# A change to a kernel

A Trainium2 kernel in Tile for eight cores. Each change is traced through the code before it is run; then its result is given, and at the end why.

## The inputs

From the reference program:

~~~python
D_MODEL = 1024
BATCH = 1
SEQ = 512
DEPTH = 1
ATTN_HEADS = 8
ATTN_HEAD_DIM = 64
ATTN_WIDTH = ATTN_HEADS * ATTN_HEAD_DIM
KV_LATENT = 128
IDX_HEADS = 8
IDX_HEAD_DIM = 64
TOPK_MAX = 256
Q_BLOCK = 128
POOL_WINDOWS = (2, 4, 8, 16)
POOL_GROUP = 128
POOL_WIDTH = len(POOL_WINDOWS) * POOL_GROUP
N_EXPERTS = 32
TOP_K_EXPERTS = 4
D_FF = 1024
SWIGLU_LIMIT = 7.0
SWIGLU_ALPHA = 1.702
MOE_BLOCK = 128
DEEPNORM_ALPHA = (2.0 * DEPTH) ** 0.25
DEEPNORM_BETA = (8.0 * DEPTH) ** -0.25
LN_EPS = 1e-5
N_MOD = 6
IN_SIZES = (ATTN_WIDTH, KV_LATENT, IDX_HEADS * IDX_HEAD_DIM, IDX_HEAD_DIM, IDX_HEADS, POOL_WIDTH, 2 * D_MODEL)
IN_COLS = sum(IN_SIZES)
kernel_name = 'hybrid_dsa_pool_moe_deepnorm_block'
_drawn_inputs = setup_float32
def setup_float32(seed: int = 0) -> dict:
    key = jax.random.key(0)
    ks = jax.random.split(key, 24)
    f32 = jnp.float32
    L, D, E, F, R = DEPTH, D_MODEL, N_EXPERTS, D_FF, KV_LATENT
    nrm = lambda k, shape, s: jax.random.normal(k, shape, f32) * s
    return {
        'x': nrm(ks[0], (BATCH, SEQ, D), 1.0),
        'c': nrm(ks[1], (BATCH, D), 1.0),
        'w_ada': nrm(ks[2], (L, D, N_MOD * D), 0.5 * D ** -0.5),
        'b_ada': nrm(ks[3], (L, N_MOD * D), 0.01),
        'w_in': nrm(ks[4], (L, D, IN_COLS), D ** -0.5),
        'kv_norm_g': 1.0 + nrm(ks[5], (L, R), 0.02),
        'w_uk': nrm(ks[6], (L, R, ATTN_HEADS, ATTN_HEAD_DIM), R ** -0.5),
        'w_uv': nrm(ks[7], (L, R, ATTN_HEADS, ATTN_HEAD_DIM), R ** -0.5),
        'w_pool_group': nrm(ks[8], (L, len(POOL_WINDOWS), POOL_GROUP, POOL_GROUP), POOL_GROUP ** -0.5),
        'pool_scale': 1.0 + nrm(ks[9], (L, POOL_WIDTH), 0.02),
        'w_branch_attn': nrm(ks[10], (L, ATTN_WIDTH, D), ATTN_WIDTH ** -0.5),
        'w_branch_pool': nrm(ks[11], (L, POOL_WIDTH, D), POOL_WIDTH ** -0.5),
        'w_out': nrm(ks[12], (L, D, D), D ** -0.5 * DEEPNORM_BETA),
        'ln1_g': 1.0 + nrm(ks[13], (L, D), 0.02),
        'ln1_b': nrm(ks[14], (L, D), 0.02),
        'w_router': nrm(ks[15], (L, D, E), D ** -0.5),
        'b_router': nrm(ks[16], (L, E), 0.01),
        'w_gate_up': nrm(ks[17], (L, E, D, 2 * F), D ** -0.5),
        'b_gate_up': nrm(ks[18], (L, E, 2 * F), 0.01),
        'w_down': nrm(ks[19], (L, E, F, D), F ** -0.5 * DEEPNORM_BETA),
        'b_down': nrm(ks[20], (L, E, D), 0.01),
        'ln2_g': 1.0 + nrm(ks[21], (L, D), 0.02),
        'ln2_b': nrm(ks[22], (L, D), 0.02),
    }
def setup_float32(seed=0):
    import zlib
    import numpy as np
    out = dict(_drawn_inputs(seed))
    spreads = {}
    factors = {'b_ada': 5.966,
     'kv_norm_g': 34.57,
     'pool_scale': 119.619,
     'b_router': 22.889,
     'b_gate_up': 55.741,
     'b_down': 39.512,
     'ln2_g': 21.023,
     'ln2_b': 21.408}
    for name, (base, spread) in spreads.items():
        noise = np.random.default_rng([zlib.crc32(name.encode()), seed]).standard_normal(out[name].shape)
        drawn = base * np.exp(spread * noise) if base else spread * noise
        out[name] = __import__('jax').numpy.asarray(drawn.astype(out[name].dtype))
    for name, factor in factors.items():
        out[name] = (out[name] * factor).astype(out[name].dtype)
    return out
def setup_inputs():
    return {k: jnp.asarray(v).astype(jnp.bfloat16) for k, v in setup_float32(0).items()}
~~~

## The kernel

This version passes the check below. Parts that the changes do not touch are left out, as marked.

~~~python
from concourse import mybir
import concourse.bass as bass
from concourse.dve_ops import TENSOR_ADD_SAT, TENSOR_MUL_SAT
BF = mybir.dt.bfloat16
F32 = mybir.dt.float32
I32 = mybir.dt.int32
ALU = mybir.AluOpType
ACTF = mybir.ActivationFunctionType
GROUPS = [list(range(8))]
ALPHA = 2.0 ** 0.25
EPS = 1e-5
NEG = -1.0e30
CAP = 192
STEP = 208
REPL = -3.0e38
def input_shard_spec():
    A = ("core_a", "core_b", "hbm")
    return {
        "w_ada": (None, None, A),
        "w_gate_up": (None, A, None, None),
        "b_gate_up": (None, A, None),
        "w_down": (None, A, None, None),
    }
def kernel(tc, ins, outs):
    nc = tc.nc
    V, S, G, T, SP = nc.vector, nc.scalar, nc.gpsimd, nc.tensor, nc.sync
# ... lines 27 to 30 left out
    with es:
        P0 = es.enter_context(tc.sbuf_pool(name="p0", bufs=1))
        PS = es.enter_context(tc.psum_pool(name="ps", bufs=8))
        SA = es.enter_context(tc.sbuf_pool(name="sa", bufs=1))
        WT = es.enter_context(tc.sbuf_pool(name="wt", bufs=1))
        def wt(shape, dt, name, off, bufs=1, tag=None):
            return WT.tile(shape, dt, name=name, tag=tag or name, bufs=bufs, offset=int(off * 1024))
        def ps(shape, dt=F32):
            return PS.tile(shape, dt, name="ps", tag="ps")
        def bc(ap, n):
            return ap.unsqueeze(2).broadcast_to([ap.shape[0], ap.shape[1], n])
        wgu = [[None] * 4 for e in range(4)]
        wdn = [[None] * 2 for e in range(4)]
        def load_slot(e, pool, slot, off, parts, after=None, sfx="", halves=None):
            gv = ins["w_gate_up"][0, e].rearrange("(k p) f -> p k f", p=128)
            dv = ins["w_down"][0, e].rearrange("(k p) f -> p k f", p=128)
            for i in parts:
                if i < 4:
                    c, lst, src = (0, 2, 1, 3)[i], wgu[e], gv
                else:
                    c, lst, src = i - 4, wdn[e], dv
                src = src[:, :, 512 * c:512 * c + 512]
                if halves != (1,):
                    lst[c] = pool.tile([128, 8, 512], BF, name=f"w{slot}{i}{sfx}", tag=f"w{slot}{i}", bufs=1, offset=int((off + 8 * i) * 1024))
                t = lst[c]
                for h in halves or range(2):
                    load(t[:, 4 * h:4 * h + 4, :], src[:, 4 * h:4 * h + 4, :], after=after)
        def wcol(w, k, col):
            return w[col // 512][:, k, col % 512:col % 512 + 128]
        es1 = ExitStack()
        ST = es1.enter_context(tc.sbuf_pool(name="st", bufs=1))
        ET = mybir.EngineType
# ... lines 63 to 66 left out
        wu = wt([128, 8, 512], BF, "wu", 39.125)
# ... lines 68 to 77 left out
        cv = P0.tile([8, 128], BF, name="cv")
        vpa = P0.tile([48, 128], BF, name="vpa")
        vp = P0.tile([40, 128], BF, name="vp")
        brb = P0.tile([64, 32], BF, name="brb")
        wr = P0.tile([128, 8, 32], BF, name="wr")
        bgu = P0.tile([64, 128], BF, name="bgu")
        sync_dep = mybir.DependencyInfo(mybir.DependencyClass.Sync, mybir.DependencyReason.DATA)
        chain = []
        def load(out, in_, depth=3, after=None):
            d = SP.dma_start(out=out, in_=in_)
            if len(chain) >= depth:
                tc.add_manual_dep(d.ins, chain[-depth].ins.name, sync_dep, reason="bounds the DMA queue ahead of exchanges")
            if after is not None:
                tc.add_manual_dep(d.ins, after.ins.name, sync_dep, reason="keeps the queue free for an exchange")
            chain.append(d)
            return d
        win = ins["w_in"][0].rearrange("(k p) f -> p k f", p=128)
        wad = ins["w_ada"][0].rearrange("(k p) f -> p k f", p=128)
        xv = ins["x"][0].rearrange("(c p) f -> p c f", p=128)
        with tc.manual_schedule(engines={ET.PE, ET.DVE, ET.Activation, ET.Pool, ET.SP}):
# ... lines 98 to 103 left out
            dum = P0.tile([128, 1], F32, name="dum")
            V.memset(dum[:], 0.0)
            S.activation(dum[:], dum[:], ACTF.Tanh)
            ident = P0.tile([128, 128], BF, name="ident")
            G.memset(ident[:], 0.0)
            G.affine_select(ident[:], ident[:], [[-1, 128]], ALU.not_equal, 1.0, base=0, channel_multiplier=1)
            rci = ST.tile([128, 16], I32, name="rci")
            G.iota(rci[:], [[1, 16]], base=1, channel_multiplier=0)
            mall = P0.tile([128, 8, 6], F32, name="mall")
            x1cm = tc.collective(replica_groups=GROUPS, shared_outs=[mall[:]], sems=1)
            x1c = x1cm.__enter__()
            psc = ps([128, 8], BF)
            T.transpose(psc[:], cv[:], ident[0:8, 0:8])
            c32 = P0.tile([128, 8], F32, name="c32")
            V.tensor_copy(c32[:], psc[:])
            ct = P0.tile([128, 8], F32, name="ct")
# ... lines 120 to 122 left out
            chl = P0.tile([128, 8, 2], BF, name="chl")
            V.tensor_copy(chl[:, :, 0], c32[:])
            V.tensor_tensor(chl[:, :, 1], c32[:], chl[:, :, 0], op=ALU.subtract)
            ones = P0.tile([128, 128], BF, name="ones")
            V.memset(ones[:], 1.0)
            onemb = P0.tile([128, 128], BF, name="onemb")
            V.memset(onemb[:], 1.0 / 1024.0)
            ddt = P0.tile([128, 128], F32, name="ddt")
            V.memset(ddt[:], 0.0)
            epst = P0.tile([128, 1], F32, name="epst")
            V.memset(epst[:], EPS)
            hms = P0.tile([128, 8], F32, name="hms")
            V.memset(hms[:], 1.0)
            V.memset(hms[:, 0:1], 0.0)
            qib = ST.tile([128, 4, 2, 128], BF, name="qib")
            V.memset(qib[:], 0.0)
            qb = ST.tile([128, 4, 128], BF, name="qb", tag="qb")
            V.memset(qb[:], 0.0)
            cst = ST.tile([128, 960], BF, name="cst", tag="cst")
            V.memset(cst[:], 0.0)
            xT = ST.tile([128, 8, 528], BF, name="xT", tag="xT")
            V.memset(xT[:, :, 0:16], 0.0)
            tri = P0.tile([128, 128], BF, name="tri")
            V.memset(tri[:], 1.0)
            def warm0(n):
                pdm = ps([128, 512])
                for i in range(n):
                    T.matmul(pdm[:], ident[:], ident[:].unsqueeze(1).broadcast_to([128, 4, 128]), start=True, stop=True)
            hm = P0.tile([128, 1], F32, name="hm")
            V.tensor_copy(hm[:], hms[:, bass.ds(pid, 1)])
            nhm = P0.tile([128, 1], F32, name="nhm")
            V.tensor_scalar(nhm[:], hm[:], -1.0, 1.0, op0=ALU.mult, op1=ALU.add)
            rcf = ST.tile([128, 16], F32, name="rcf")
            V.tensor_copy(rcf[:], rci[:])
            rc = ST.tile([128, 4, 64], F32, name="rc")
            rcd = ST.tile([128, 4, 16], F32, name="rcd")
            for g, w in enumerate((2, 4, 8, 16)):
                V.memset(rc[:, g, :], 1.0 / w)
                V.tensor_scalar(rcd[:, g, :], rcf[:], float(w), float(w), op0=ALU.min, op1=ALU.subtract)
            for g, w in enumerate((2, 4, 8, 16)):
                V.tensor_scalar(rcd[:, g, :], rcd[:, g, :], nhm[:], float(w), op0=ALU.mult, op1=ALU.add)
            V.reciprocal(rc[:, :, 0:16], rcd[:])
            al = ST.tile([33, 4, 128], BF, name="al")
            for h in range(8):
                V.memset(al[:, h // 2, (h % 2) * 64:(h % 2) * 64 + 64], 2.0 ** -(h + 1))
            pva = ps([128, 48], BF)
            T.transpose(pva[:], vpa[:], ident[0:48, 0:48])
            bada = P0.tile([128, 48], F32, name="bada")
            V.tensor_copy(bada[:], pva[:])
            on2 = P0.tile([2, 128], F32, name="on2")
            V.memset(on2[:], 1.0)
            warm0(11)
            pmod = ps([128, 6, 2])
            for m in range(6):
                for k in range(8):
                    T.matmul(pmod[:, m, :], wada[:, k, 128 * m:128 * m + 128], chl[:, k, :], start=k == 0, stop=k == 7)
            mown = P0.tile([128, 6], F32, name="mown")
            mtmp = P0.tile([128, 6, 2], F32, name="mtmp")
# ... lines 181 to 192 left out
            NV = r0
# ... lines 194 to 197 left out
            for h in range(2):
                load(wu[:, 4 * h:4 * h + 4, :], win[:, 4 * h:4 * h + 4, 1224:1736])
            load(wpg[:], ins["w_pool_group"][0].rearrange("g c d -> c g d"))
            load(wuv[:], ins["w_uv"][0].rearrange("r h d -> r (h d)"))
            wbav = ins["w_branch_attn"][0].rearrange("(k p) f -> p k f", p=128)
            wbpv = ins["w_branch_pool"][0].rearrange("(k p) f -> p k f", p=128)
            for h in range(2):
                load(wbp[:, 2 * h:2 * h + 2, :], wbpv[:, 2 * h:2 * h + 2, :])
            for h in range(2):
                load(wba[:, 2 * h:2 * h + 2, :], wbav[:, 2 * h:2 * h + 2, :])
            SP.dma_start(out=brb[:], in_=ins["b_router"][0].partition_broadcast(64))
            SP.dma_start(out=wr[:], in_=ins["w_router"][0].rearrange("(k p) f -> p k f", p=128))
            SP.dma_start(out=bgu[:], in_=ins["b_gate_up"][0].rearrange("e (c p) -> (e c) p", p=128))
            for b in (0, 64, -64):
                G.affine_select(ddt[:], ddt[:], [[-1, 128]], ALU.not_equal, 1.0, base=b, channel_multiplier=1)
            for hf in range(2):
                G.affine_select(cst[64 * hf:64 * hf + 64, :], cst[64 * hf:64 * hf + 64, :], [[-1, 960]], ALU.is_ge, NEG, base=448, channel_multiplier=1)
            iot_i = ST.tile([128, CAP], I32, name="iot_i", tag="iot_i")
            G.iota(iot_i[:], [[1, CAP]], base=1, channel_multiplier=0)
            iot = P0.tile([128, CAP], F32, name="iot")
            G.tensor_copy(iot[:], iot_i[:])
            G.affine_select(tri[:], tri[:], [[1, 128]], ALU.is_gt, 0.0, base=0, channel_multiplier=-1)
            x1c.remote_dma_broadcast_einops(mall[:], mown[:], remote_sem=x1c.sems[0], repeat="R p f -> S p R f")
            kpi = ST.tile([33, 512], I32, name="kpi", tag="t3")
            kp = ST.tile([33, 512], BF, name="kp")
            G.memset(kpi[:], 0)
            G.iota(kpi[0:1, :], [[256, 2], [0, 256]], base=0, channel_multiplier=0)
            G.iota(kpi[32:33, :], [[0, 2], [1, 256]], base=0, channel_multiplier=0)
            x1c.wait_inc(x1c.sems[0], 16, acquire=[mall[:]])
            x1cm.__exit__(None, None, None)
            G.tensor_copy(kp[:], kpi[:])
            warm0(9)
            def x_t(c2, j):
                pt = ps([128, 4, 256], BF)
                for k in range(4):
                    for c in range(2):
                        T.transpose(pt[:, k, 128 * c:128 * c + 128], xr[:, 2 * c2 + c, 128 * (4 * j + k):128 * (4 * j + k) + 128], ident[:])
                (S.copy if j else V.tensor_copy)(xT[:, 4 * j:4 * j + 4, 16 + 256 * c2:272 + 256 * c2], pt[:])
            x_t(0, 0)
            x_t(0, 1)
            mod = P0.tile([128, 48], F32, name="mod")
            V.tensor_tensor(mod[:], mall[:].rearrange("p r f -> p (r f)"), bada[:], op=ALU.add)
            sc1 = P0.tile([128, 8], F32, name="sc1")
            V.tensor_scalar(sc1[:], mod[:, 8:16], 1.0, None, op0=ALU.add)
            sh1 = mod[:, 0:8]
            kw32 = SA.tile([128, 8, 64], F32, name="kw32", tag="kw32", offset=38912)
            kwh = SA.tile([128, 8, 2, 64], BF, name="kwh", tag="kwh", offset=34816)
            kwl = SA.tile([128, 8, 2, 64], BF, name="kwl", tag="kwl", offset=36864)
            def kw_hi(h):
                js = slice(4 * h, 4 * h + 4)
                V.tensor_tensor(kw32[:, js], wki[:, js, 0:64], bc(sc1[:, js], 64), op=ALU.mult)
                S.copy(kwh[:, js], kw32[:, js].unsqueeze(2).broadcast_to([128, 4, 2, 64]))
            def kw_lo(h):
                js = slice(4 * h, 4 * h + 4)
                V.tensor_tensor(kwl[:, js, 0], kw32[:, js], kwh[:, js, 0], op=ALU.subtract)
                V.tensor_copy(kwl[:, js, 1], kwl[:, js, 0])
            kw_hi(0)
            shl = P0.tile([128, 8, 2], BF, name="shl")
            V.tensor_copy(shl[:, :, 0], sh1)
            V.tensor_tensor(shl[:, :, 1], sh1, shl[:, :, 0], op=ALU.subtract)
            x_t(1, 0)
            x_t(1, 1)
            kw_lo(0)
            xo = ST.tile([128, 8, 80], BF, name="xo")
            V.tensor_copy(xo[:], xT[:, :, bass.ds(pid * 64, 80)])
            kw_hi(1)
            h32 = SA.tile([128, 8, 80], F32, name="h32", tag="h32", offset=45056)
            hh = ST.tile([128, 8, 80], BF, name="hh")
            hl = ST.tile([128, 8, 64], BF, name="hl")
            def own_h(h):
                for k in range(4 * h, 4 * h + 4):
                    if k % 2:
                        S.activation(h32[:, k], xo[:, k], ACTF.Identity, scale=sc1[:, k:k + 1], bias=sh1[:, k:k + 1])
                    else:
                        V.tensor_scalar(h32[:, k], xo[:, k], sc1[:, k:k + 1], sh1[:, k:k + 1], op0=ALU.mult, op1=ALU.add)
                S.copy(hh[:, 4 * h:4 * h + 4], h32[:, 4 * h:4 * h + 4])
# ... lines 274 to 276 left out
            cau = ST.tile([128, 512], BF, name="cau")
# ... lines 278 to 280 left out
            cwh = SA.tile([128, 8, 128], BF, name="cwh", tag="cwh", offset=28672)
# ... lines 282 to 289 left out
            for h in range(2):
                for i, w in enumerate((kwh, kwl)):
                    for k in range(4 * h, 4 * h + 4):
                        T.matmul(pk[:], w[:, k].rearrange("p a b -> p (a b)"), xT[:, k, 16:528], start=(h == i == 0 and k == 0), stop=(h == i == 1 and k == 7))
            kb2 = P0.tile([128, 2], F32, name="kb2")
            V.tensor_copy(kb2[:], pkb[:])
            kb = P0.tile([128, 1], F32, name="kb")
            V.tensor_tensor(kb[:], kb2[:, 0:1], kb2[:, 1:2], op=ALU.add)
            pw = ps([128, 8])
            for r in (slice(0, 64), slice(64, 128)):
                for i, h_ in enumerate((hh[:, :, 16:80], hl[:])):
                    for k in range(8):
                        T.matmul(pw[r, :], h_[:, k], wki[:, k, 64:72], start=i == 0 and k == 0, stop=i == 1 and k == 7)
            pqs = []
            for gp in range(2):
                pq = ps([128, 2, 64])
                for g in (2 * gp, 2 * gp + 1):
                    for i, h_ in enumerate((hh[:, :, 16:80], hl[:])):
                        for k in range(8):
                            T.matmul(pq[:, g % 2, :], wqi[:, k, 128 * g:128 + 128 * g], h_[:, k], start=i == 0 and k == 0, stop=i == 1 and k == 7)
                pqs.append(pq)
            kih = ST.tile([128, 512], BF, name="kih", tag="kih")
            S.activation(kih[:], pk[:], ACTF.Identity, bias=kb[:])
            kil = ST.tile([128, 512], BF, name="kil", tag="kil")
            V.scalar_tensor_tensor(kil[:], pk[:], kb[:], kih[:], op0=ALU.add, op1=ALU.subtract)
            wi = P0.tile([128, 4], F32, name="wi")
            for hf in range(2):
                r = slice(64 * hf, 64 * hf + 64)
                S.copy(wi[r, :], pw[r, :].rearrange("p (g t) -> p g t", t=2)[:, :, hf])
            for gp in range(2):
                gs = slice(2 * gp, 2 * gp + 2)
                for hf in range(2):
                    r = slice(64 * hf, 64 * hf + 64)
                    S.copy(qib[r, gs, 0, r], pqs[gp][r])
                for hf in range(2):
                    r = slice(64 * hf, 64 * hf + 64)
                    V.tensor_tensor(qib[r, gs, 1, r], pqs[gp][r], qib[r, gs, 0, r], op=ALU.subtract)
            acc = ST.tile([128, 512], F32, name="acc", tag="t4")
            for g in range(4):
                pd = ps([128, 512])
                T.matmul(pd[:], qib[:, g, 0, :], kih[:], start=True, stop=False)
                T.matmul(pd[:], qib[:, g, 1, :], kih[:], start=False, stop=False)
                T.matmul(pd[:], qib[:, g, 0, :], kil[:], start=False, stop=True)
                if g == 0:
                    V.tensor_scalar(acc[:], pd[:], 0.0, wi[:, 0:1], op0=ALU.max, op1=ALU.mult)
                else:
                    rl = ST.tile([128, 512], F32, name="rl", tag="rl", bufs=2)
                    S.activation(rl[:], pd[:], ACTF.Relu)
                    V.scalar_tensor_tensor(acc[:], rl[:], wi[:, g:g + 1], acc[:], op0=ALU.mult, op1=ALU.add)
            psc2 = ps([128, 512])
            T.matmul(psc2[:], ddt[:], acc[:], start=True, stop=True)
            scr = ST.tile([128, 512], F32, name="scr", tag="t5")
            V.tensor_tensor(scr[:], psc2[:], cau[:], op=ALU.add)
        tc.no_sync_barrier()
        hall = P0.tile([128, 4, 1024], BF, name="hall")
        gall = P0.tile([128, 4, 32], BF, name="gall")
        gt = P0.tile([128, 16, 64], BF, name="gt")
        x2cm = tc.collective(replica_groups=GROUPS, shared_outs=[hall[:], gall[:], gt[:]], sems=3)
        x2c = x2cm.__enter__()
        load_slot(0, SA, "A", 0, [0, 1, 2, 4, 5])
        t1b = tc.manual_schedule(engines={ET.PE, ET.DVE, ET.Activation, ET.Pool})
        t1b.__enter__()
        mx = P0.tile([128, 8], F32, name="mx")
        selb = ST.tile([128, 512], BF, name="selb", tag="t1")
        for r in range(16):
            V.max(mx[:], scr[:])
            V.match_replace(scr[:], mx[:], scr[:], REPL)
        V.tensor_scalar(selb[:], scr[:], -2.0e38, NEG, op0=ALU.is_gt, op1=ALU.mult)
        pv = ps([128, 40], BF)
        T.transpose(pv[:, 0:NV], vp[0:NV, :], ident[0:NV, 0:NV])
        vT = P0.tile([128, 40], F32, name="vT")
        S.copy(vT[:, 0:NV], pv[:, 0:NV])
        def vcol(nm, n):
            return vT[:, vec[nm]:vec[nm] + n]
        pcb = ps([2, 128])
        for k in range(8):
            T.matmul(pcb[:], shl[:, k, :], wck[:, k, :], start=k == 0, stop=k == 7)
        cb = P0.tile([2, 128], F32, name="cb")
        S.copy(cb[:], pcb[:])
        pc = ps([128, 4, 128])
        for c in range(4):
            for k in range(8):
                T.matmul(pc[:, c, :], xT[:, k, 16 + 128 * c:144 + 128 * c], cwh[:, k, :], start=k == 0, stop=False)
            T.matmul(pc[:, c, :], on2[:], cb[:], start=False, stop=True)
        csq = ST.tile([128, 4, 128], BF, name="csq", tag="t10")
        ssq = P0.tile([128, 4], F32, name="ssq")
        for c in range(4):
            S.activation(csq[:, c, :], pc[:, c, :], ACTF.Square, accum_out=ssq[:, c:c + 1])
        mhalf = P0.tile([128, 4], F32, name="mhalf")
        G.memset(mhalf[:], -0.5)
        G.tensor_scalar(ssq[:], ssq[:], 1.0 / 128.0, EPS, op0=ALU.mult, op1=ALU.add)
        G.tensor_tensor(ssq[:], ssq[:], mhalf[:], op=ALU.pow)
        ck = ST.tile([128, 4, 128], BF, name="ck")
        for c in range(4):
            S.activation(ck[:, c, :], pc[:, c, :], ACTF.Copy, scale=ssq[:, c:c + 1])
        pgb = ps([128, 2, 2])
        for c in range(2):
            for k in range(8):
                T.matmul(pgb[:, c, :], wgp[:, k, 128 * c:128 * c + 128], shl[:, k, :], start=k == 0, stop=k == 7)
        gb2 = P0.tile([128, 2, 2], F32, name="gb2")
        S.activation(gb2[:], pgb[:], ACTF.Copy, scale=0.5)
        gbh = P0.tile([128, 2], F32, name="gbh")
        G.tensor_tensor(gbh[:], gb2[:, :, 0], gb2[:, :, 1], op=ALU.add)
        for c in range(2):
            pg = ps([128, 512])
            for k in range(8):
                T.matmul(pg[:], wgs[:, k, 128 * c:128 * c + 128], xT[:, k, 16:528], start=k == 0, stop=k == 7)
            S.activation(gts[:, :, c, :], pg[:].rearrange("p (r t) -> p r t", r=8), ACTF.Tanh, scale=0.5, bias=gbh[:, c:c + 1])
        pck = ps([128, 512], BF)
        for c in range(4):
            T.transpose(pck[:, 128 * c:128 * c + 128], ck[:, c, :], ident[:])
        ckT = ST.tile([128, 512], BF, name="ckT")
        S.activation(ckT[:], pck[:], ACTF.Copy, scale=vcol("kv_norm_g", 1))
        pu = ps([128, 4, 80])
        for g in range(4):
            for k in range(8):
                T.matmul(pu[:, g, :], wu[:, k, 128 * g:128 * g + 128], hh[:, k, :], start=k == 0, stop=k == 7)
        u32 = ST.tile([128, 4, 80], F32, name="u32")
        S.copy(u32[:], pu[:])
        puk = ps([128, 512], BF)
        for g in range(4):
            T.transpose(puk[:, 128 * g:128 * g + 128], wuk[:, 128 * g:128 * g + 128], ident[:])
        pqq = ps([128, 4, 64])
        for g in range(4):
            for k in range(8):
                T.matmul(pqq[:, g, :], wq[:, k, 128 * g:128 * g + 128], hh[:, k, 16:80], start=k == 0, stop=k == 7)
        ukT = ST.tile([128, 512], BF, name="ukT", tag="kil")
        S.copy(ukT[:], puk[:])
        for hf in range(2):
            r = slice(64 * hf, 64 * hf + 64)
            S.copy(qb[r, :, r], pqq[r, :, :])
        pls = []
        for g in range(4):
            pl = ps([128, 512])
            T.matmul(pl[:], al[:, g, :], kp[:], start=True, stop=False)
            T.matmul(pl[:], ident[:], cau[:], start=False, stop=False)
            pls.append(pl)
        pql = ps([128, 512])
        for g in range(4):
            T.matmul(pql[:, 128 * g:128 * g + 128], ukT[:, 128 * g:128 * g + 128], qb[:, g, :], start=True, stop=True)
        ql = ST.tile([128, 512], BF, name="ql", tag="kih")
        S.activation(ql[:], pql[:], ACTF.Copy, scale=0.125)
        x2c.remote_dma_broadcast_einops(gt[:].rearrange("p (r c) t -> p r (c t)", r=8), gts[:].rearrange("p r c t -> p (r c t)"), remote_sem=x2c.sems[2], rearrange="R p (S f) -> S p R f", sizes={"S": 8})
        G.tensor_scalar(u32[:, :, 0:16], u32[:, :, 0:16], hm[:], None, op0=ALU.mult)
        poo = ST.tile([128, 4, 64], BF, name="poo")
        for g, w in enumerate((2, 4, 8, 16)):
            cur = u32[:, g, :]
            n = 80
            st = 1
            while st < w:
                nx = ST.tile([128, 80], F32, name=f"pw{g}_{st}", tag=f"pw{st}")
                G.tensor_tensor(nx[:, 0:n - st], cur[:, st:n], cur[:, 0:n - st], op=ALU.add)
                cur = nx[:, 0:n - st]
                n -= st
                st *= 2
            pm = ST.tile([128, 64], F32, name=f"pm{g}", tag="pm")
            G.tensor_tensor(pm[:], cur[:, n - 64:n], rc[:, g, :], op=ALU.mult)
            G.tensor_tensor(poo[:, g, :], pm[:], u32[:, g, 16:80], op=ALU.subtract)
        for g in range(4):
            T.matmul(pls[g][:], ql[:, 128 * g:128 * g + 128], ckT[:], start=False, stop=False)
        pyp = ps([128, 4, 64])
        for g in range(4):
            T.matmul(pyp[:, g, :], wpg[:, g, :], poo[:, g, :], start=True, stop=True)
        yp = ST.tile([128, 4, 64], BF, name="yp")
        for g in range(4):
            S.activation(yp[:, g, :], pyp[:, g, :], ACTF.Copy, scale=vcol("pool_scale", 4)[:, g:g + 1])
        sc2 = P0.tile([128, 8], F32, name="sc2")
        G.tensor_scalar(sc2[:], mod[:, 32:40], 1.0, None, op0=ALU.add)
        g1h = P0.tile([128, 8], F32, name="g1h")
        G.tensor_scalar(g1h[:], mod[:, 16:24], 0.5, None, op0=ALU.mult)
        hA = P0.tile([128, 8], F32, name="hA")
        G.tensor_tensor(hA[:], vcol("ln1_g", 8), sc2[:], op=ALU.mult)
        hB = P0.tile([128, 8], F32, name="hB")
        G.tensor_tensor(hB[:], vcol("ln1_b", 8), sc2[:], op=ALU.mult)
        G.tensor_tensor(hB[:], hB[:], mod[:, 24:32], op=ALU.add)
        axo = wt([128, 8, 64], F32, "axo", 31.125)
        G.tensor_scalar(axo[:], xo[:, :, 16:80], ALPHA, None, op0=ALU.mult)
        sm = P0.tile([128, 4], F32, name="sm")
        rs = P0.tile([128, 4], F32, name="rs")
        pp2 = ST.tile([128, 2, 4, 512], BF, name="pp2", tag="xT")
        pr = pp2[:, 0]
        prT = pp2[:, 1]
        mxg = P0.tile([128, 4], F32, name="mxg")
        S.activation(dum[:], epst[:], ACTF.Exp)
        warm0(20)
        for g in range(4):
            T.matmul(pls[g][:], ident[:], selb[:], start=False, stop=True)
        for g in range(4):
            V.tensor_reduce(mxg[:, g:g + 1], pls[g][:], axis=mybir.AxisListType.X, op=ALU.max, negate=True)
            S.activation(pr[:, g, :], pls[g][:], ACTF.Exp, bias=mxg[:, g:g + 1], accum_out=sm[:, g:g + 1])
        pbp = ps([128, 8, 64])
        for j in range(8):
            for k in range(4):
                T.matmul(pbp[:, j, :], wbp[:, k, 128 * j:128 * j + 128], yp[:, k, :], start=k == 0, stop=k == 3)
        mp = ST.tile([128, 8, 64], F32, name="mp", tag="t7")
        bp = ST.tile([128, 8, 64], F32, name="bp", tag="t8")
        S.copy(bp[:], pbp[:])
        x2c.wait_inc(x2c.sems[2], 16, acquire=[gt[:]])
        G.tensor_tensor(mp[:], gt[:, 8:16, :], bp[:], op=ALU.mult)
        G.tensor_tensor(mp[:], mp[:], bp[:], op=ALU.add)
        pbt = ps([128, 64], BF)
        T.transpose(pbt[:], bgu[:], ident[0:64, 0:64])
        bT = P0.tile([128, 4, 16], F32, name="bT")
        S.copy(bT[:].rearrange("p a b -> p (a b)"), pbt[:])
        G.tensor_scalar(bT[:, :, 8:16], bT[:, :, 8:16], 1.0, None, op0=ALU.add)
        for g in range(4):
# ... lines 496 to 498 left out
        for g in range(4):
            for c in range(4):
                T.transpose(pps[c][:, 128 * g:128 * g + 128], pr[:, g, 128 * c:128 * c + 128], ident[:])
        for c in range(4):
            (V.tensor_copy if c % 2 else S.copy)(prT[:, c, :], pps[c][:])
        ol = ST.tile([128, 512], BF, name="ol", tag="t10")
        ya = ST.tile([128, 4, 64], BF, name="ya")
        for hf in range(2):
            cs = slice(256 * hf, 256 * hf + 256)
            pol = ps([128, 256])
            for c in range(4):
                T.matmul(pol[:], ck[:, c, :], prT[:, c, cs], start=c == 0, stop=c == 3)
            if hf:
                S.activation(ol[:, cs], pol[:], ACTF.Copy, scale=vcol("kv_norm_g", 1))
            else:
                V.tensor_scalar(ol[:, cs], pol[:], vcol("kv_norm_g", 1), None, op0=ALU.mult)
        for hf in range(2):
            pya = ps([128, 2, 128])
            for gg in range(2):
                g = 2 * hf + gg
                T.matmul(pya[:, gg, :], wuv[:, 128 * g:128 * g + 128], ol[:, 128 * g:128 * g + 128], start=True, stop=True)
            cp = S.copy if hf else V.tensor_copy
            cp(ya[0:64, 2 * hf:2 * hf + 2, :], pya[0:64, :, 0:64])
            cp(ya[64:128, 2 * hf:2 * hf + 2, :], pya[64:128, :, 64:128])
        S.activation(dum[:], epst[:], ACTF.Sqrt)
        ma = ST.tile([128, 8, 64], F32, name="ma", tag="t8")
# ... lines 525 to 544 left out
        SB = es.enter_context(tc.sbuf_pool(name="sb", bufs=1, reuse_waits="tile"))
        def warm(n):
            pdm = ps([128, 512])
            for i in range(n):
                T.matmul(pdm[:], ident[:], hot, start=True, stop=True)
        def layernorm_T(psum_half, gain, base, zz, zs, out, then=None):
# ... lines 551 to 563 left out
            vr = P0.tile([128, 64], F32, name="lnvr", bufs=2)
# ... lines 565 to 576 left out
        def pout_half(hf):
            pout = ps([128, 4, 64])
            for j in range(4 * hf, 4 * hf + 4):
                for k in range(8):
                    T.matmul(pout[:, j % 4, :], wo[:, k, 128 * j:128 * j + 128], mix[:, k, :], start=k == 0, stop=k == 7)
            return pout[:]
# ... lines 583 to 590 left out
        def to_h2(hf):
            for kk in range(2):
                k = 4 * hf + kk
                S.activation(h2[:, k, :], nT[:, k, :], ACTF.Identity, scale=hA[:, k:k + 1], bias=hB[:, k:k + 1])
                k += 2
                V.tensor_scalar(h2[:, k, :], nT[:, k, :], hA[:, k:k + 1], hB[:, k:k + 1], op0=ALU.mult, op1=ALU.add)
            S.copy(h2b[:, 4 * hf:4 * hf + 2, :], h2[:, 4 * hf:4 * hf + 2, :])
            V.tensor_copy(h2b[:, 4 * hf + 2:4 * hf + 4, :], h2[:, 4 * hf + 2:4 * hf + 4, :])
        layernorm_T(pout_half, g1h, axo, zz, zs, nT[:], to_h2)
        warm(8)
        for hf in range(2):
            ph = ps([64, 512], BF)
            for k in range(4):
                T.transpose(ph[:, 128 * k:128 * k + 128], h2b[:, 4 * hf + k, :], ident[:])
            (S.copy if hf else V.tensor_copy)(h2o[:, 512 * hf:512 * hf + 512], ph[:])
        x2c.remote_dma_broadcast_einops(hall[:], h2o[:], remote_sem=x2c.sems[0], repeat="R (c i) d -> S (R i) c d", sizes={"c": 4, "i": 16})
        S.activation(dum[:], epst[:], ACTF.Exp)
        V.tensor_tensor(h2l[:], h2[:], h2b[:], op=ALU.subtract)
        prt = ps([64, 32])
        for k in range(8):
            T.matmul(prt[:], h2b[:, k, :], wr[:, k, :], start=k == 0, stop=False)
        for k in range(8):
            T.matmul(prt[:], h2l[:, k, :], wr[:, k, :], start=False, stop=k == 7)
        warm(6)
        lgt = P0.tile([64, 32], F32, name="lgt")
        V.tensor_tensor(lgt[:], prt[:], brb[:], op=ALU.add)
        m8 = P0.tile([64, 8], F32, name="m8")
        V.max(m8[:], lgt[:])
        nm1 = P0.tile([64, 1], F32, name="nm1")
        V.tensor_scalar(nm1[:], m8[:, 0:1], -1.0, None, op0=ALU.mult)
        V.memset(m8[:, 4:8], 3.0e38)
        lw = P0.tile([64, 32], F32, name="lw")
        V.match_replace(lw[:], m8[:], lgt[:], REPL)
        ex = P0.tile([64, 32], F32, name="ex")
        S.activation(ex[:], lgt[:], ACTF.Exp, bias=nm1[:])
        V.scalar_tensor_tensor(ex[:], lw[:], -2.0e38, ex[:], op0=ALU.is_lt, op1=ALU.mult)
        sg = P0.tile([64, 1], F32, name="sg")
        V.tensor_reduce(sg[:], ex[:], axis=mybir.AxisListType.X, op=ALU.add)
        V.reciprocal(sg[:], sg[:])
        go = P0.tile([64, 32], BF, name="go")
        V.tensor_scalar(go[:], ex[:], sg[:], None, op0=ALU.mult)
        x2c.remote_dma_broadcast_einops(gall[:], go[:], remote_sem=x2c.sems[1], repeat="R (c i) d -> S (R i) c d", sizes={"c": 4, "i": 16})
        pgt_ = ps([32, 64], BF)
        T.transpose(pgt_[:], go[:], ident[0:64, 0:64])
        goT = P0.tile([32, 64], BF, name="goT")
        goi = S.copy(goT[:], pgt_[:])
        load_slot(1, WT, "C", 35.125, [4], halves=(1,), after=goi)
        load_slot(1, WT, "C", 35.125, [5], after=goi)
        load_slot(2, SB, "B", 0, range(6))
        warm(10)
        x1 = wt([128, 8, 64], F32, "x1", 33.125)
        G.tensor_tensor(x1[:], nT[:], bc(vcol("ln1_g", 8), 64), op=ALU.mult)
        G.tensor_tensor(x1[:], x1[:], bc(vcol("ln1_b", 8), 64), op=ALU.add)
        G.tensor_scalar(x1[:], x1[:], ALPHA, None, op0=ALU.mult)
        x2c.wait_inc(x2c.sems[1], 16, acquire=[gall[:]])
        x2c.wait_inc(x2c.sems[0], 16, acquire=[hall[:]])
        x2cm.__exit__(None, None, None)
        mk = P0.tile([128, 4, 4], BF, name="mk")
        gown = gall[:, :, bass.ds(pid * 4, 4)]
        V.tensor_scalar(mk[:], gown, 0.0, None, op0=ALU.is_gt)
        gowf = P0.tile([128, 4, 4], F32, name="gowf")
        V.tensor_copy(gowf[:], gown)
        ppos = ps([128, 4, 4])
        T.matmul(ppos[:].rearrange("p a b -> p (a b)"), tri[:], mk[:].rearrange("p a b -> p (a b)"), start=True, stop=False)
        for d in range(1, 4):
            T.matmul(ppos[:, d:4, :].rearrange("p a b -> p (a b)"), ones[:], mk[:, 0:4 - d, :].rearrange("p a b -> p (a b)"), start=False, stop=d == 3)
        pos = P0.tile([128, 4, 4], F32, name="pos")
        V.scalar_tensor_tensor(pos[:], ppos[:], 1.0, mk[:], op0=ALU.add, op1=ALU.mult)
        mo_off = [0.0]
        mo_tags = {}
        def mo(shape, dt, name, tag=None, bufs=1):
            tag = tag or name
            if tag not in mo_tags:
                n = 1
                for d in shape[1:]:
                    n *= d
                n = n * (2 if dt == BF else 4)
                n = (n + 31) // 32 * 32
                mo_tags[tag] = mo_off[0]
                mo_off[0] += n * bufs / 1024.0
                assert mo_off[0] <= 35.125, mo_off
            return wt(shape, dt, name, mo_tags[tag], bufs=bufs, tag=tag)
        def one_hot(e, sel=None):
            if sel is None:
                sel = mo([128, 4, CAP], BF, f"sel{e}", tag="sel")
            for c in range(4):
                V.tensor_scalar(sel[:, c, :], iot[:], pos[:, c, e:e + 1], None, op0=ALU.is_equal)
            return sel
        pcn = ps([128, 4])
        for c in range(4):
            T.matmul(pcn[:], ones[:], mk[:, c, :], start=c == 0, stop=c == 3)
        cnf = P0.tile([128, 8], F32, name="cnf")
        V.tensor_scalar(cnf[:, 0:4], pcn[:], 1.0, float(CAP), op0=ALU.max, op1=ALU.min)
        V.tensor_copy(cnf[:, 4:8], pcn[:])
        cni = P0.tile([128, 8], I32, name="cni")
        V.tensor_copy(cni[:], cnf[:])
        Z = (0, 1)
        PK = 4 * CAP
        MULBIG = 3.0e38
        g2 = mod[:, 40:48]
        def mul(out, a, b):
            V.custom_op(TENSOR_MUL_SAT, out=out, in0=a, in1=b, s0=MULBIG, s1=-MULBIG)
# ... lines 693 to 710 left out
        def swi_in(e, q, pgt, pln):
            g_, s_, l_ = [mo([128, 2, STEP], BF, f"{nm}{e}_{q}", tag=nm + "_", bufs=2) for nm in "gsl"]
            vr, vb, ar = V.shape_register(e), V.shape_register(4 + e), S.shape_register(e)
            for dst, src, col, hi, lo in ((g_, pgt, 2 * q, 7.0, -MULBIG), (l_, pln, 8 + 2 * q, 8.0, -6.0)):
                b = bT[:, e, col:col + 2].unsqueeze(2).broadcast_to([128, 2, CAP])
                V.custom_op(TENSOR_ADD_SAT, out=dst[:, :, 0:CAP].shape_from_register(vr), in0=src[:, :, 0:CAP].shape_from_register(vr), in1=b.shape_from_register(vb), s0=hi, s1=lo)
                if dst is g_:
                    S.activation(s_[:, :, 0:CAP].shape_from_register(ar), g_[:, :, 0:CAP].shape_from_register(ar), ACTF.Sigmoid, scale=1.702)
            return q, g_, s_, l_
        def swi_out(e, act, q, g_, s_, l_):
            vr = V.shape_register(e)
            gv, sv, lv = [t[:, :, 0:CAP].shape_from_register(vr) for t in (g_, s_, l_)]
            mul(lv, lv, gv)
            mul(act[:, 2 * q:2 * q + 2, 0:CAP].shape_from_register(vr), lv, sv)
# ... lines 725 to 756 left out
        def gated_select():
            sg_ = P0.tile([128, 4, PK], BF, name="selg")
            G.memset(sg_[:], 0.0)
            for e in range(4):
                cols = slice(0, CAP) if e == 0 else bass.ds(gbase[e - 1], CAP)
                for c in range(4):
                    G.tensor_scalar(sg_[:, c, cols], iot[:], pos[:, c, e:e + 1], gowf[:, c, e:e + 1], op0=ALU.is_equal, op1=ALU.mult)
            return sg_
        def sel_t(sg_, b, selT):
            pt = ps([128, 512], BF)
            for c in range(4):
                T.transpose(pt[:, 128 * c:128 * c + 128], sg_[:, c, 128 * b:128 * b + 128], ident[:])
            o, i_ = selT.rearrange("p (r c i) -> p c r i", r=8, c=4), pt[:].rearrange("p (c r i) -> p c r i", c=4, r=8)
            (V.tensor_copy if b % 2 else S.copy)(o, i_)
# ... lines 771 to 799 left out
        def sb(shape, dt, name, tag):
            return SB.tile(shape, dt, name=name, tag="slow_" + tag, offset=1024 * sb_off[tag])
        def slow_block(e, base, yacc):
            sel = sb([128, 4, CAP], BF, f"sel{e}_{base}", tag="sel")
            sg_ = sb([128, 4, 128], BF, f"selg{e}_{base}", tag="selg")
# ... lines 805 to 841 left out
        if True:
# ... lines 843 to 846 left out
            def load_counts(en, et):
                _, nrow[et] = nc.values_load_multi_w_load_instructions(cni[0:1, 0:4], engines=[et], min_val=1, max_val=CAP, skip_runtime_bounds_check_because="the loaded values are clamped on DVE")
                for e in range(4):
                    n = nrow[et][e]
                    if en is T:
                        T.move_shape([T.shape_register(e)], [((1, n), Z, Z, Z)])
                        continue
                    en.move_shape([en.shape_register(e), en.shape_register(4 + e), en.shape_register(8 + e)], [((1, n), (STEP, 2), Z, Z), ((0, n), (1, 2), Z, Z), ((1, n), (CAP, 2), Z, Z)])
# ... lines 855 to 859 left out
            bs = P0.tile([128, 8, 64], F32, name="bs")
# ... lines 861 to 867 left out
            thr = P0.tile([128, 5], F32, name="thr")
            for b in range(5):
                G.memset(thr[:, b:b + 1], 128.0 * (b + 1))
            bsf = P0.tile([128, 4], F32, name="bsf")
# ... lines 872 to 874 left out
            nbf = P0.tile([128, 2, 5], F32, name="nbf")
# ... lines 876 to 878 left out
            bsi = P0.tile([128, 14], I32, name="bsi")
# ... lines 880 to 911 left out
            yb = [SB.tile([128, 6, 512], BF, name=f"yb{hf}", tag=f"yb{hf}", offset=1024 * 6 * hf) for hf in range(2)]
            selT = SB.tile([128, 6, 512], BF, name="selT", tag="selT", offset=1024 * 12)
# ... lines 914 to 925 left out
                x3c.remote_dma_broadcast_einops(yrcv[:, hf], ysrc[:, hf].rearrange("p r k t -> p (r k t)"), remote_sem=x3c.sems[hf], rearrange="R p (S f) -> S p R f", sizes={"S": 8})
# ... lines 927 to 929 left out
            def pys_half(hf):
                p = ps([128, 4, 64])
                for r in range(8):
                    T.matmul(p[:].rearrange("p a b -> p (a b)"), ident[:], yrcv[:, hf, r, :], start=r == 0, stop=r == 7)
                return p[:]
            z2 = wt([128, 8, 64], F32, "z2", 35.125 + 16)
            def tail(sfx, halves, base):
                oall = [wt([128, 4, 512], BF, f"oall{hf}{sfx}", 35.125 + 32 + 4 * hf, tag=f"oall{hf}") for hf in range(2)]
                x4cm = tc.collective(replica_groups=GROUPS, shared_outs=[oall[0][:], oall[1][:]], sems=2)
# ... lines 939 to 944 left out
                def affine(hf):
                    for kk in (0, 2, 1, 3):
                        k = 4 * hf + kk
                        o, i_ = o2[:, k, :].rearrange("p (c i) -> p i c", c=4), n2[:, k, :].rearrange("p (i c) -> p i c", c=4)
                        if kk < 2:
                            S.activation(o, i_, ACTF.Identity, scale=lg2[:, k:k + 1], bias=lb2[:, k:k + 1])
                        else:
                            V.tensor_scalar(o, i_, lg2[:, k:k + 1], lb2[:, k:k + 1], op0=ALU.mult, op1=ALU.add)
# ... lines 953 to 966 left out
            mka = P0.tile([128, 4, 32], BF, name="mka")
# ... lines 968 to 971 left out
            cmi = P0.tile([128, 1], I32, name="cmi")
            cmf = P0.tile([128, 1], F32, name="cmf")
# ... lines 974 to 977 left out
            with tc.If(cmx[0] > CAP):
# ... lines 979 to 988 left out
                ysl = SB.tile([128, 8, 8, 64], BF, name="ysl", tag="ysl", offset=1024 * 20)
                yrl = SB.tile([128, 8, 512], BF, name="yrl", tag="yrl", offset=1024 * 28)
                V.tensor_copy(ysl[:], yacc[:].rearrange("p k (r t) -> p r k t", r=8))
                with tc.collective(replica_groups=GROUPS, shared_outs=[yrl[:]], sems=1) as x5c:
                    x5c.remote_dma_broadcast_einops(yrl[:], ysl[:].rearrange("p r k t -> p (r k t)"), remote_sem=x5c.sems[0], rearrange="R p (S f) -> S p R f", sizes={"S": 8})
# ... lines 994 to 997 left out
                ex2 = SB.tile([128, 8, 64], F32, name="ex2", tag="ex2", offset=1024 * 36)
# ... lines 999 to 1002 left out
~~~

## The check

Each version is built for the chip and then run in the instruction-level simulator with its race detector on. The run must end, and the outputs must be finite and agree with the reference within bounds. A version can fail by a data race, a semaphore race, a deadlock, NaN or inf, wrong values, a read of memory that it has not written, or a refusal by the build. The simulator fills memory that was never written with NaN and refuses most reads of bytes that still belong to an earlier tile. Tile gives a tile its slot at its first write; tiles of one tag take their slots in the order in which the code first writes them, while other ready work may be reordered; a deadlock over slots is found when the kernel is built.

## Change 1, to the kernel above

~~~diff
--- before.py
+++ after.py
@@ -134,7 +134,7 @@
             hms = P0.tile([128, 8], F32, name="hms")
             V.memset(hms[:], 1.0)
             V.memset(hms[:, 0:1], 0.0)
-            qib = ST.tile([128, 4, 2, 128], BF, name="qib")
+            qib = ST.tile([128, 4, 2, 128], BF, name="qib", tag="qib")
             V.memset(qib[:], 0.0)
             qb = ST.tile([128, 4, 128], BF, name="qb", tag="qb")
             V.memset(qb[:], 0.0)
@@ -152,6 +152,10 @@
             V.tensor_copy(hm[:], hms[:, bass.ds(pid, 1)])
             nhm = P0.tile([128, 1], F32, name="nhm")
             V.tensor_scalar(nhm[:], hm[:], -1.0, 1.0, op0=ALU.mult, op1=ALU.add)
+            swp = ST.tile([128, 128], F32, name="swp")
+            rvs = ST.tile([128, 128], F32, name="rvs")
+            V.memset(rvs[:], 0.0)
+            negd = ST.tile([128, 128], BF, name="negd")
             rcf = ST.tile([128, 16], F32, name="rcf")
             V.tensor_copy(rcf[:], rci[:])
             rc = ST.tile([128, 4, 64], F32, name="rc")
@@ -210,6 +214,7 @@
             SP.dma_start(out=bgu[:], in_=ins["b_gate_up"][0].rearrange("e (c p) -> (e c) p", p=128))
             for b in (0, 64, -64):
                 G.affine_select(ddt[:], ddt[:], [[-1, 128]], ALU.not_equal, 1.0, base=b, channel_multiplier=1)
+            G.affine_select(rvs[:], rvs[:], [[1, 128]], ALU.not_equal, 1.0, base=-127, channel_multiplier=1)
             for hf in range(2):
                 G.affine_select(cst[64 * hf:64 * hf + 64, :], cst[64 * hf:64 * hf + 64, :], [[-1, 960]], ALU.is_ge, NEG, base=448, channel_multiplier=1)
             iot_i = ST.tile([128, CAP], I32, name="iot_i", tag="iot_i")
@@ -336,10 +341,15 @@
                     rl = ST.tile([128, 512], F32, name="rl", tag="rl", bufs=2)
                     S.activation(rl[:], pd[:], ACTF.Relu)
                     V.scalar_tensor_tensor(acc[:], rl[:], wi[:, g:g + 1], acc[:], op0=ALU.mult, op1=ALU.add)
-            psc2 = ps([128, 512])
-            T.matmul(psc2[:], ddt[:], acc[:], start=True, stop=True)
-            scr = ST.tile([128, 512], F32, name="scr", tag="t5")
-            V.tensor_tensor(scr[:], psc2[:], cau[:], op=ALU.add)
+            psc2 = ps([128, 256])
+            for kh in range(2):
+                r, cs = slice(64 * kh, 64 * kh + 64), slice(256 * kh, 256 * kh + 256)
+                T.matmul(psc2[r, :], ident[r, r], cau[r, cs], start=True, stop=False)
+                T.matmul(psc2[r, :], ddt[:, 0:64], acc[:, cs], start=False, stop=True)
+            V.tensor_tensor(swp[:], ddt[:], ident[:], op=ALU.subtract)
+            V.tensor_scalar(negd[:], ddt[:], NEG, None, op0=ALU.mult)
+            sc0 = ST.tile([128, 256], F32, name="sc0")
+            S.copy(sc0[:], psc2[:])
         tc.no_sync_barrier()
         hall = P0.tile([128, 4, 1024], BF, name="hall")
         gall = P0.tile([128, 4, 32], BF, name="gall")
@@ -349,12 +359,37 @@
         load_slot(0, SA, "A", 0, [0, 1, 2, 4, 5])
         t1b = tc.manual_schedule(engines={ET.PE, ET.DVE, ET.Activation, ET.Pool})
         t1b.__enter__()
-        mx = P0.tile([128, 8], F32, name="mx")
-        selb = ST.tile([128, 512], BF, name="selb", tag="t1")
+        lst = ST.tile([128, 16, 8], F32, name="lst")
+        scr = ST.tile([128, 256], F32, name="scr", tag="t5")
         for r in range(16):
-            V.max(mx[:], scr[:])
-            V.match_replace(scr[:], mx[:], scr[:], REPL)
-        V.tensor_scalar(selb[:], scr[:], -2.0e38, NEG, op0=ALU.is_gt, op1=ALU.mult)
+            V.max(lst[:, r, :], psc2[:] if r == 0 else scr[:])
+            if r < 15:
+                V.match_replace(scr[:], lst[:, r, :], psc2[:] if r == 0 else scr[:], REPL)
+        def merge_swap():
+            psw = ps([128, 128])
+            T.matmul(psw[:], lst[:].rearrange("p a b -> p (a b)"), swp[:], start=True, stop=True)
+            lsw = ST.tile([128, 128], F32, name="lsw")
+            V.tensor_copy(lsw[:], psw[:])
+            return lsw
+        def merge(lsw):
+            pcr = ps([128, 128])
+            T.matmul(pcr[:], lsw[:], rvs[:], start=True, stop=True)
+            ls = lst[:].rearrange("p a b -> p (a b)")
+            um = ST.tile([128, 2, 128], F32, name="um", tag="t4")
+            for kh, op in enumerate((ALU.is_lt, ALU.is_le)):
+                r = slice(64 * kh, 64 * kh + 64)
+                V.tensor_tensor(um[r, 0], ls[r], pcr[r], op=op)
+            V.scalar_tensor_tensor(um[:, 1], um[:, 0], 3.0e38, ls, op0=ALU.mult, op1=ALU.add)
+            th = P0.tile([128, 2], F32, name="th")
+            V.tensor_reduce(th[:, 0:1], um[:, 1], axis=mybir.AxisListType.X, op=ALU.min)
+            eq = ST.tile([128, 2, 256], F32, name="eq", tag="qib")
+            V.tensor_scalar(eq[:, 0], sc0[:], th[:, 0:1], None, op0=ALU.is_equal)
+            V.tensor_scalar(um[:, 0], um[:, 1], th[:, 0:1], 0.0, op0=ALU.is_equal, op1=ALU.add, accum_out=th[:, 1:2])
+            V.tensor_tensor_scan(eq[:, 1], eq[:, 0], eq[:, 0], 0.0, op0=ALU.add, op1=ALU.max)
+            V.scalar_tensor_tensor(eq[:, 0], eq[:, 1], th[:, 1:2], eq[:, 0], op0=ALU.is_gt, op1=ALU.mult)
+            selb = ST.tile([128, 256], BF, name="selb", tag="t1")
+            V.scalar_tensor_tensor(selb[:], sc0[:], th[:, 0:1], eq[:, 0], op0=ALU.is_lt, op1=ALU.add)
+            return selb
         pv = ps([128, 40], BF)
         T.transpose(pv[:, 0:NV], vp[0:NV, :], ident[0:NV, 0:NV])
         vT = P0.tile([128, 40], F32, name="vT")
@@ -382,6 +417,12 @@
         ck = ST.tile([128, 4, 128], BF, name="ck")
         for c in range(4):
             S.activation(ck[:, c, :], pc[:, c, :], ACTF.Copy, scale=ssq[:, c:c + 1])
+        pu = ps([128, 4, 80])
+        for g in range(4):
+            for k in range(8):
+                T.matmul(pu[:, g, :], wu[:, k, 128 * g:128 * g + 128], hh[:, k, :], start=k == 0, stop=k == 7)
+        u32 = ST.tile([128, 4, 80], F32, name="u32")
+        S.copy(u32[:], pu[:])
         pgb = ps([128, 2, 2])
         for c in range(2):
             for k in range(8):
@@ -400,12 +441,6 @@
             T.transpose(pck[:, 128 * c:128 * c + 128], ck[:, c, :], ident[:])
         ckT = ST.tile([128, 512], BF, name="ckT")
         S.activation(ckT[:], pck[:], ACTF.Copy, scale=vcol("kv_norm_g", 1))
-        pu = ps([128, 4, 80])
-        for g in range(4):
-            for k in range(8):
-                T.matmul(pu[:, g, :], wu[:, k, 128 * g:128 * g + 128], hh[:, k, :], start=k == 0, stop=k == 7)
-        u32 = ST.tile([128, 4, 80], F32, name="u32")
-        S.copy(u32[:], pu[:])
         puk = ps([128, 512], BF)
         for g in range(4):
             T.transpose(puk[:, 128 * g:128 * g + 128], wuk[:, 128 * g:128 * g + 128], ident[:])
@@ -445,8 +480,11 @@
             pm = ST.tile([128, 64], F32, name=f"pm{g}", tag="pm")
             G.tensor_tensor(pm[:], cur[:, n - 64:n], rc[:, g, :], op=ALU.mult)
             G.tensor_tensor(poo[:, g, :], pm[:], u32[:, g, 16:80], op=ALU.subtract)
+        lsw = merge_swap()
         for g in range(4):
             T.matmul(pls[g][:], ql[:, 128 * g:128 * g + 128], ckT[:], start=False, stop=False)
+        selb = merge(lsw)
+        warm0(4)
         pyp = ps([128, 4, 64])
         for g in range(4):
             T.matmul(pyp[:, g, :], wpg[:, g, :], poo[:, g, :], start=True, stop=True)
@@ -471,9 +509,10 @@
         prT = pp2[:, 1]
         mxg = P0.tile([128, 4], F32, name="mxg")
         S.activation(dum[:], epst[:], ACTF.Exp)
-        warm0(20)
-        for g in range(4):
-            T.matmul(pls[g][:], ident[:], selb[:], start=False, stop=True)
+        for g in range(4):
+            for kh in range(2):
+                r = slice(64 * kh, 64 * kh + 64)
+                T.matmul(pls[g][:, 256 * kh:256 * kh + 256], negd[r, :], selb[r, :], start=False, stop=kh == 1)
         for g in range(4):
             V.tensor_reduce(mxg[:, g:g + 1], pls[g][:], axis=mybir.AxisListType.X, op=ALU.max, negate=True)
             S.activation(pr[:, g, :], pls[g][:], ACTF.Exp, bias=mxg[:, g:g + 1], accum_out=sm[:, g:g + 1])
@@ -637,7 +676,7 @@
         load_slot(1, WT, "C", 35.125, [4], halves=(1,), after=goi)
         load_slot(1, WT, "C", 35.125, [5], after=goi)
         load_slot(2, SB, "B", 0, range(6))
-        warm(10)
+        warm(7)
         x1 = wt([128, 8, 64], F32, "x1", 33.125)
         G.tensor_tensor(x1[:], nT[:], bc(vcol("ln1_g", 8), 64), op=ALU.mult)
         G.tensor_tensor(x1[:], x1[:], bc(vcol("ln1_b", 8), 64), op=ALU.add)
~~~

### Trace

1. The diff, hunk by hunk.
   - `qib` gets an explicit tag.
   - `swp`, `rvs` and `negd` are new in ST, and `rvs` is zeroed.
   - One `affine_select` fills `rvs`.
   - `psc2` becomes [128, 256] with keys split over partition halves. `swp`, `negd` and `sc0` are written.
   - The top-k rounds run on 256 columns into `lst`. `merge_swap` and `merge` are defined, and tags t5, t4, qib and t1 are reused.
   - The `pu`/`u32` block moves before `pgb`.
   - The calls to `merge_swap`, `merge` and `warm0(4)` are added.
   - `warm0(20)` goes. The mask enters `pls` through `negd[r, :]` and `selb[r, :]`.
   - `warm(10)` becomes `warm(7)`.

2. Constants. `rvs` is zeroed, then `base=-127, channel_multiplier=1` with step 1 puts 1.0 where p + j = 127: (0,127), (64,63), (127,0). That is a reversal. `ddt` holds ones at k-m in {0, 64, -64}. `swp = ddt - ident` leaves only ±64, and `negd` is `ddt` times -1e30. Each is fully written before any read.

3. `psc2`. For kh=0, `ident[0:64, 0:64]` with `cau[0:64, 0:256]` starts the group on partitions 0-63. Then `ddt[:, 0:64]` (k=m and k=m+64) adds the sum of both halves of `acc`. For kh=1 the output is partitions 64-127 and keys 256-511. Does the second start clear the first group? The Trainium skill's PSUM page makes the cleared region bank × quadrants written, here quadrants 2-3, so kh=0 survives. The K=64 matmul of kh=0 and that of kh=1 use different row halves, but a K=128 matmul lies between them and their output quadrants are disjoint.

4. Readers of `psc2`. `S.copy(sc0[:], psc2[:])` and `V.max` read one bank from two engines. Both are accesses of one Tile tensor, and Tile serialises two engines on one bank within a tensor, so they are ordered. `V.match_replace` takes its values from SBUF and its data from PSUM, leaving one PSUM tensor input.

5. The rounds. r=0 reads `psc2`, and `match_replace` writes all 256 columns of `scr`. r=7 reads `scr`. r=15 takes the last eight and skips the replace. `lst` therefore holds 128 descending values, all written. REPL never enters it, because 256 candidates exist for 128 places.

6. The merge. `psw[m, n]` = `lst[n±64, m]`, and with `rvs`, `pcr[m, n]` = `lst[m±64, 127-n]`. Half 0 loses on `is_lt` and half 1 on `is_le`, so equal values go to the lower keys. The survivors are a prefix of each sorted half, 128 in total. Position 0 compares A[0] with B[127], position 64 A[64] with B[63], and position 127 A[127] with B[0]. This matches the sixteen former rounds of eight.

7. Thresholds. Losers get +3.0e38, which stays under the fp32 maximum, and winners add 0 and stay bit-exact. `th[:, 0:1]` is each half's smallest winner and `th[:, 1:2]` counts winners equal to it. Does a half with no winner break? Then th is 3.0e38 even for masked values, since 1e30 is below its rounding step. `sc0 < th` is 1 everywhere, so every key is dropped as intended. The scan state (eq + state) max eq is a running count. Ties past the winner count are dropped, in key order. `selb` values 0 and 1 are exact in bf16.

8. Tags. `um` (1024 bytes) follows `acc` under t4, whose last read is the `ddt` matmul. `eq` (2048 bytes) follows `qib` (2048 bytes), last read by the `pd` matmuls. Both later tiles are first written after those reads in program order, and Tile places the release waits. ST gains 3328 bytes in new tags and loses up to 1536 in t5 and t1. Other users of those tags may be in left-out lines, so no total can be formed.

9. Slots of `ps`. Four `pls` tiles stay live, leaving four for `pql`, `psw`, `pcr`, `pdm`, `pyp` and `pbp` in turn. `psw` waits for `lst`, which VectorE finishes without needing later PE work. `pcr` follows the `ql` matmuls, whose inputs come from ScalarE earlier in its order. `pyp` needs only `poo`, and its reader on ScalarE precedes the Exp work. No cycle appears. The moved `pu` block reads `wu` and `hh`, both written earlier, and its `u32` readers still follow.

10. The mask matmuls. For g=0, kh=0: `negd[0:64, :]`, K=64, M=128, columns 0-255 of `pls[0]`. It places -1e30·selb[k] on m=k and m=k+64. For kh=1, `negd[64:128, :]` does the same into columns 256-511. The values are right, and start=False adds onto bits set by the earlier full-width matmuls. What separates the two in time? Operands at partitions 0 and 64 put them in different row halves of the array. Both outputs cover all 128 partitions of one 2 KiB bank, so all four quadrants are shared. They are adjacent on the PE queue with no instruction between, and the same holds for g=1, 2 and 3.

11. Which rule governs that pair? The Trainium skill's PSUM page says different row tiles cannot access one PSUM bank at the same time, that software must order them, and that such writes raise a collision at four or more fp32 columns. Each matmul here writes 256. The skill's TensorE page states that matmuls in distinct row groups run concurrently, starting about 4 ns apart, so queue order does not separate them. Tile gives two TensorE instructions queue order only, which does not cover row tiles. `negd` and `selb` are finished before both, so nothing delays kh=1. The pair stays open, for g=0 through g=3. In the former code one K=128 `ident` matmul per bank did this work.

12. Remaining places. `warm0(4)` and `warm(7)` only write scratch PSUM. `tensor_scalar` with `accum_out` reduces with add over 128 ones and zeros, giving an exact count. All VectorE operand pairs start in the same quadrant.

13. Weighing. Selection arithmetic, first writes, tags and slots hold. The one open access is the back-to-back pair of K=64 matmuls on disjoint row halves writing one bank of `pls[g]`, met at g=0 on every schedule. The forecast is a PSUM bank conflict, with real doubt over whether the simulator models concurrent row tiles. If it does not, the version should pass.

Verdict before the run: it fails with a data race (chance of passing: 47 in 100).

### Result

The version failed with a data race.

~~~text
concourse.bass_interp.WorkerRaceCondition: Worker process crashed during simulation: 2 (exit code 1), 3 (exit code 1), 5 (exit code 1), 8 (exit code 1)
Worker 2 raised bass_rust.PsumBankConflict: PSUM bank conflict (core 1): PE WRITE(ps_883) and the earlier PE WRITE(ps_883) both use PSUM bank 2, partitions 0-31, and nothing orders them: the earlier instruction is PE instruction #844 and engine PE is only synchronized with PE instructions through #826. PSUM collision: two Tensor Engine matmuls from different row tiles (stationary operands at SBUF partitions 0 and 64, tiling mode 64x128) write the same PSUM bank quadrant (partitions 0-127 and 0-127) without ordering. The PE array runs different row tiles of one tiling mode concurrently; on trn2 [cut]
Prior Instruction I-991 :  PE Matmult wait:S[DVE_88]>=120 out=[dt.float32@ps_883_set:[[512, 128], [1, 256]]] in=[dt.bfloat16@selb_958_set:[[256, 64], [1, 256]], dt.bfloat16@negd_197_set:[[128, 64], [1, 128]]] start_tensor_calc=False stop_tensor_calc=False tile_size=(64, 128) tile_position=(0, 0) ldweights=False  layer=timed_kernel
Current Instruction I-992 :  PE Matmult out=[dt.float32@ps_883_set+256:[[512, 128], [1, 256]]] in=[dt.bfloat16@selb_958_set+16384:[[256, 64], [1, 256]], dt.bfloat16@negd_197_set+8192:[[128, 64], [1, 128]]] start_tensor_calc=False stop_tensor_calc=True tile_size=(64, 128) tile_position=(64, 0) ldweights=False  update:S[PE_88]+=2 layer=timed_kernel
Prior Instruction Traceback:
File "kernel.py", line 515, in kernel
T.matmul(pls[g][:, 256 * kh:256 * kh + 256], negd[r, :], selb[r, :], start=False, stop=kh == 1)
Current Instruction Traceback:
File "kernel.py", line 515, in tile_own
~~~

## Trying a fix

Steps 10 and 11 found this. I-991 and I-992 are the two halves of `pls[0]`, `ps_883`, at tile positions (0, 0) and (64, 0), on bank 2 with queue order only. The repair here is to supply one K=128 row tile per bank write.

~~~diff
--- before.py
+++ after.py
@@ -388,6 +388,9 @@
             V.tensor_tensor_scan(eq[:, 1], eq[:, 0], eq[:, 0], 0.0, op0=ALU.add, op1=ALU.max)
             V.scalar_tensor_tensor(eq[:, 0], eq[:, 1], th[:, 1:2], eq[:, 0], op0=ALU.is_gt, op1=ALU.mult)
-            selb = ST.tile([128, 256], BF, name="selb", tag="t1")
-            V.scalar_tensor_tensor(selb[:], sc0[:], th[:, 0:1], eq[:, 0], op0=ALU.is_lt, op1=ALU.add)
+            selb = ST.tile([128, 512], BF, name="selb", tag="t4")
+            V.memset(selb[:], 0.0)
+            for kh in range(2):
+                r, cs = slice(64 * kh, 64 * kh + 64), slice(256 * kh, 256 * kh + 256)
+                V.scalar_tensor_tensor(selb[r, cs], sc0[r], th[r, 0:1], eq[r, 0], op0=ALU.is_lt, op1=ALU.add)
             return selb
         pv = ps([128, 40], BF)
@@ -511,7 +514,5 @@
         S.activation(dum[:], epst[:], ACTF.Exp)
         for g in range(4):
-            for kh in range(2):
-                r = slice(64 * kh, 64 * kh + 64)
-                T.matmul(pls[g][:, 256 * kh:256 * kh + 256], negd[r, :], selb[r, :], start=False, stop=kh == 1)
+            T.matmul(pls[g][:], negd[:], selb[:], start=False, stop=True)
         for g in range(4):
             V.tensor_reduce(mxg[:, g:g + 1], pls[g][:], axis=mybir.AxisListType.X, op=ALU.max, negate=True)
~~~

The zero blocks of `selb` keep each key half to its own columns, so one full-height matmul per `pls[g]` gives the same sums and leaves no second row tile. The 1024-byte `selb` fits the t4 slot that `acc` sizes at 2048, and `um` is last read before the memset. The remaining risk is a later fault in the untested merge arithmetic, or a left-out user of t4. A pass is the likelier outcome. Chance of passing: 84 in 100.

The patched version passed the check.

The run confirms that one K=128 matmul per `pls[g]` removes the conflict and that the merge arithmetic agrees with the reference within the check's bounds; the patched version was not run on a chip. It also bears out the t4 reuse. The patch cures the fault. It gives up the half-width mask matmuls and the [128, 256] `selb`; the narrowed top-k rounds and the merge stay. No other printed place needs mending.

## Why change 1 failed

The deciding rule is in the message and in the Trainium skill's PSUM page: different row tiles of one tiling mode may not write one bank quadrant unordered, and disjoint columns do not help. Before the change, one matmul on `ident[:]` and `selb[:]` contracted 128 rows and wrote the whole bank, so no second row tile existed there.

The hazard is real on a chip: that page measured error 1004 for such writes at four or more fp32 columns. This kernel on a chip: not run.

The trace in hindsight. The forecast was right, and steps 10 and 11 decided it.

Step 13's doubt, whether the simulator models concurrent row tiles, is settled: it does. Step 8 could form no space total because of left-out lines; the patched version, with `selb` moved from t1 to t4, builds and passes. Step 3's `psc2` groups are unchanged there and pass, as do the merge arithmetic and the slots.

To carry over. When matmuls of one tiling mode run on different row tiles, as a 128-row matmul split into halves on operands at partitions 0 and 64 does, check whether two that nothing orders write the same PSUM bank and quadrant. Disjoint columns and PE queue order do not separate row tiles.
